# A change to a kernel

A Trainium2 kernel in raw Bass. Each change is traced through the code before it is run; then its result is given, and at the end why.

## The inputs

From the reference program:

~~~python
D_MODEL = 1024
BATCH = 1
SEQ = 256
DEPTH = 2
HEAD_DIM = 64
Q_BLOCK = 128
ROPE_THETA = 10000.0
NORM_EPS = 1e-6
NEG_INF = -1e30
MACARON_WEIGHT = 0.5
FFN_DIM = 2816
MEM_LEN = 256
XA_HEADS = 4
XA_HEAD_DIM = D_MODEL // XA_HEADS
MLA_HEADS = 4
MLA_Q_LORA = 192
MLA_KV_LORA = 128
MLA_NOPE_DIM = 64
MLA_ROPE_DIM = 32
MLA_V_DIM = 64
NSA_HEADS = 4
NSA_CMP_LEN = 32
NSA_CMP_STRIDE = 16
NSA_CMP_HIDDEN = 256
NSA_SEL_LEN = 64
NSA_SEL_BLOCKS = 8
NSA_SEL_Q_BLOCK = 64
NSA_WINDOW = 256
NSA_FORCE_SCORE = 1e4
FOX_HEADS = 4
S5_WIDTH = 256
S5_GROUP = 16
S5_GROUPS = S5_WIDTH // S5_GROUP
S5_STATE = 64
S5_DT_MIN = 1e-3
S5_DT_MAX = 1e-1
N_MIXERS = 4
GROUP_WIDTH = 256
MIX_WIDTH = N_MIXERS * GROUP_WIDTH
MLA_IN = MLA_Q_LORA + MLA_KV_LORA + MLA_ROPE_DIM
NSA_IN = NSA_HEADS * HEAD_DIM + 6 * HEAD_DIM + 3 * NSA_HEADS
FOX_IN = 3 * FOX_HEADS * HEAD_DIM + FOX_HEADS
S5_IN = S5_WIDTH
IN_WIDTH = MLA_IN + NSA_IN + FOX_IN + S5_IN
~~~

The reference program's inputs, by name, type and shape:

~~~text
x: float32 [1, 256, 1024]
mem: float32 [1, 256, 1024]
ffn1_pre_g: float32 [2, 1024]
ffn1_w_gate: float32 [2, 1024, 2816]
ffn1_w_up: float32 [2, 1024, 2816]
ffn1_w_down: float32 [2, 2816, 1024]
ffn1_post_g: float32 [2, 1024]
mix_pre_g: float32 [2, 1024]
mix_w_in: float32 [2, 1024, 2032]
mla_q_norm_g: float32 [2, 192]
mla_w_uq: float32 [2, 192, 384]
mla_kv_norm_g: float32 [2, 128]
mla_w_ukv: float32 [2, 128, 512]
nsa_cmp_pos: float32 [2, 2, 32, 64]
nsa_phi_w1: float32 [2, 2, 2048, 256]
nsa_phi_b1: float32 [2, 2, 256]
nsa_phi_w2: float32 [2, 2, 256, 64]
nsa_gate_b: float32 [2, 12]
fox_f_b: float32 [2, 4]
s5_lambda_re: float32 [2, 16, 64]
s5_lambda_im: float32 [2, 16, 64]
s5_log_dt: float32 [2, 16]
s5_b_re: float32 [2, 16, 64, 16]
s5_b_im: float32 [2, 16, 64, 16]
s5_c_re: float32 [2, 16, 16, 64]
s5_c_im: float32 [2, 16, 16, 64]
s5_d: float32 [2, 16, 16]
s5_glu_w: float32 [2, 256, 256]
s5_glu_b: float32 [2, 256]
mix_group_g: float32 [2, 4, 256]
mix_w_out: float32 [2, 1024, 1024]
mix_post_g: float32 [2, 1024]
xa_pre_g: float32 [2, 1024]
xa_mem_g: float32 [2, 1024]
xa_w_q: float32 [2, 1024, 1024]
xa_w_kv: float32 [2, 1024, 2048]
xa_w_o: float32 [2, 1024, 1024]
xa_post_g: float32 [2, 1024]
ffn2_pre_g: float32 [2, 1024]
ffn2_w_gate: float32 [2, 1024, 2816]
ffn2_w_up: float32 [2, 1024, 2816]
ffn2_w_down: float32 [2, 2816, 1024]
ffn2_post_g: float32 [2, 1024]
~~~

## The kernel

This version passes the check below. Parts that the changes do not touch are left out, as marked.

~~~python
from contextlib import ExitStack
import numpy as np
import concourse.bass as bass
from concourse import mybir
F32 = mybir.dt.float32
F32R = mybir.dt.float32r
ALU = mybir.AluOpType
ACT = mybir.ActivationFunctionType
AX = mybir.AxisListType
DEPTH, S, D, F = 2, 256, 1024, 2816
P = 128
TT = S // P
KT = D // P
UC = 256
UNIT = KT * UC
FU = F // UC
H, HD = 4, 64
MLA_D, MLA_R, MLA_Q, MLA_KV = 96, 32, 192, 128
QK_T = 96
# ... lines 20 to 27 left out
EPS = 1e-6
NEG = -1e30
GELU_A, GELU_S = 0.044715, 0.7978845608028654
I_CQ, I_CKV, I_KPE, I_NQ = 0, 192, 320, 352
I_KC, I_VC, I_KSL, I_VSL, I_KW, I_VW, I_G = 608, 672, 736, 800, 864, 928, 992
I_FQ, I_FK, I_FV, I_FF, I_S5, I_END = 1004, 1260, 1516, 1772, 1776, 2032
IN_UNITS = [[(I_S5, I_END)], [(I_CQ, I_CKV)], [(I_CKV, I_NQ)], [(I_NQ, I_KC)], [(I_KC, I_KW)],
            [(I_KW, I_FQ), (I_FF, I_S5)], [(I_FQ, I_FK)], [(I_FK, I_FV)], [(I_FV, I_FF)]]
N_IN = len(IN_UNITS)
IN_W = [sum(b - a for a, b in u) for u in IN_UNITS]
M_PHI = N_IN + 1
# ... lines 39 to 44 left out
SLOTS = 3
# ... lines 46 to 53 left out
SLOT_USES = [ffn_uses(0, s) + MID_N + ffn_uses(1, s) for s in range(SLOTS)]
SPLITS = [SLOT_USES[s] - sum(mid_slot(m) == s for m in PHI_M) for s in range(SLOTS)]
# ... lines 56 to 62 left out
C_GLUB, C_PHIB, C_QN, C_KVN = _cols(2), _cols(4), _cols(2), _cols(1)
C_LR, C_LI, C_LDT = (_cols(PAIRS) for _ in range(3))
C_POS, C_GB, C_FB = _cols(2 * CMP_KT), _cols(3 * H), _cols(H)
NCOL = _at
# ... lines 67 to 71 left out
K_ID, K_ONE, K_TRI, K_MASK = (_cols(P) for _ in range(4))
K_CNEG, K_C01 = _cols(TT * NC_CMP), _cols(TT * NC_CMP)
K_NCC, K_NSS, K_MCC, K_MSS = _cols(TT * HD), _cols(TT * HD), _cols(TT * MLA_R), _cols(TT * MLA_R)
K_MJ, K_MQ, K_HALF = _cols(CH + 1), _cols(NCH), _cols(3)
# ... lines 76 to 91 left out
    for cc, ss, dim in ((K_NCC, K_NSS, HD), (K_MCC, K_MSS, MLA_R)):
# ... lines 93 to 102 left out
def program(nc, x, memory, weights, cols, mats, post, consts, out, mem_scratch):
    ctx = ExitStack()
    with ctx:
        def sb(name, n, dt=F32):
            return ctx.enter_context(nc.sbuf_tensor(name, [P, n], dt))
        raw = [sb(f"raw{s}", UNIT) for s in range(SLOTS)]
        w_hi = [sb(f"w_hi{s}", UNIT, F32R) for s in range(SLOTS)]
        w_lo = [sb(f"w_lo{s}", UNIT, F32R) for s in range(SLOTS)]
# ... lines 111 to 115 left out
        work = sb("work", TT * D)
        gain = sb("gain", D)
        pcol = sb("pcol", NCOL)
        pmat = sb("pmat", NMAT)
        con = sb("con", NCONST)
        proj = sb("proj", TT * I_FV)
        mix_out = sb("mix_out", TT * 3 * 256)
# ... lines 123 to 126 left out
        nsa_q = sb("nsa_q", H * S)
# ... lines 128 to 133 left out
        PS = ctx.enter_context(nc.psum_tensor("PS", [P, 8 * 512], F32))
        def bank(b, n=1):
            return PS[:, b * 512:(b + n) * 512]
        def v3(ap_, how_, **kw):
            return ap_.rearrange(how_, **kw)
        ident = con[:, K_ID:K_ID + P]
# ... lines 140 to 142 left out
        h3 = v3(h[:, :], "p (t d) -> p t d", t=TT)
        w3 = v3(work[:, :], "p (t d) -> p t d", t=TT)
# ... lines 145 to 151 stand in the diff
        k_tok = v3(mix_out[:, TT * 384:TT * 768], "p (t h d) -> p t h d", t=TT, h=H)
        vm = v3(v_mla[:, :], "p (t h d) -> p t h d", t=TT, h=H)
        vf = v3(v_fox[:, :], "p (t h d) -> p t h d", t=TT, h=H)
# ... lines 155 to 157 left out
        qn = v3(nsa_q[:, :], "p (h s) -> p h s", h=H)
# ... lines 159 to 165 stand in the diff
        s_t0 = v3(zone[:, 2048:3072], "p (g r c) -> p g r c", g=PAIRS, r=CH)
# ... lines 167 to 183 left out
        rows_of_t = v3(PS[:, 4 * 512:], "p (k s) -> p k s", k=KT)
        y_ps = v3(PS[:, 0:4 * 512], "p (t d) -> p t d", t=TT)
# ... lines 186 to 194 left out
        flog = v3(sm(8), "p (t h) -> p t h", t=TT)
# ... lines 196 to 198 left out
        def stat(n):
            _t[0] += n
            assert _t[0] <= 160
            return st[:, _t[0] - n:_t[0]]
        NORMS = 10
        N_PF1, N_QF1, N_PM, N_MLA, N_GRP, N_QM, N_PX, N_QX, N_PF2, N_QF2 = range(NORMS)
        norm_w = [2] * NORMS
        RSTD = (0, 2, 4, 6, 7, 9, 11, 13, 15, 17)
# ... lines 207 to 212 stand in the diff
        s5_r = stat(TT)
        f_a, f_b2 = v3(stat(8), "p (t h) -> p t h", t=TT), v3(stat(8), "p (t h) -> p t h", t=TT)
# ... lines 215 to 218 left out
        sem, growth = {}, {}
        def signal(name, per_layer):
            sem[name], growth[name] = ctx.enter_context(nc.semaphore(name)), per_layer
# ... lines 222 to 225 left out
        raw_in = [signal(f"raw_in{s}", 16 * SLOT_USES[s]) for s in range(SLOTS)]
        hi_done = [signal(f"hi_done{s}", SPLITS[s]) for s in range(SLOTS)]
        split_done = [signal(f"split_done{s}", SPLITS[s]) for s in range(SLOTS)]
# ... lines 229 to 239 stand in the diff
                nsa_rope=1, nsa_v=1, nsa_t=1, nsa_kc=1, nsa_tc_act=1, nsa_tc_dve=1, blocks_done=1,
# ... lines 241 to 245 left out
                att_s=4, att_max=4, att_exp=4, att_t=4, att_tc_act=4, att_tc_dve=4, att_pv=4, att_out=4,
# ... lines 247 to 253 stand in the diff
        s_con = ctx.enter_context(nc.semaphore("con_in"))
        x_in = [ctx.enter_context(nc.semaphore(f"x_in{t}")) for t in range(TT)]
# ... lines 256 to 259 left out
        out_stored = ctx.enter_context(nc.semaphore("out_stored"))
        b_one, b_ss, b_var, b_rstd, b_xn, b_t, b_tc = (ctx.enter_context(nc.semaphore(n)) for n in (
            "start_ones", "start_ss", "start_var", "start_rstd", "start_xn", "start_t", "start_tc"))
        class Engine:
            def __init__(self, eng, name, l):
                self.e, self.name, self.l, self.k = eng, name, l, 0
            def at(self, name, n):
                return sem[name], self.l * growth[name] + n + CREDIT.get(name, 0)
            def step(self, ins):
                ins.then_inc(own[self.name], 1)
                self.k += 1
                self.e.wait_ge(own[self.name], self.l * own_steps[self.name] + self.k)
                if self.name == "pool":
                    self.e.sem_inc(pool_held)
            def end(self):
                assert self.name not in own_steps or self.k == own_steps[self.name], (self.name, self.k)
        def mid(m):
            s = mid_slot(m)
            n = ffn_uses(0, s) + sum(mid_slot(q) == s for q in range(m))
            return s, n, n - sum(mid_slot(q) == s and q < m for q in PHI_M)
        def ffn_base(f):
            at = [(s, f * (ffn_uses(0, s) + MID_N), f * (SPLITS[s] - ffn_uses(1, s))) for s in FFN_SLOTS[f]]
            (g, n, ns) = at[0]
            return [*at[:3], (g, n + FU, ns + FU)]
        FILL = [0, 8, 16, 24, 32, 40, 44]
        FI_F1, FI_MIX, FI_MEM, FI_MO, FI_XA, FI_XO, FI_F2 = range(7)
# ... lines 286 to 291 stand in the diff
        HALO = (MLA_D, HD, HD, HD + 1)
# ... lines 293 to 303 left out
        x_f = v3(x_hi[:, :].bitcast(F32), "p (k s) -> p k s", k=KT)
        hid_f = hid_hi[:, :].bitcast(F32)
        w_f = [w[:, :].bitcast(F32) for w in w_hi]
        block = ctx.enter_context(nc.Block())
        @block.sync
        def _(sp):
# ... lines 310 to 313 left out
            for l in range(DEPTH):
# ... lines 315 to 337 left out
                for m in range(N_MID):
                    s, n, ns = mid(m)
                    if m - SLOTS in PHI_M:
                        sp.wait_ge(*E.at(unit_done[s], n))
                    else:
                        sp.wait_ge(*E.at(split_done[s], ns))
# ... lines 344 to 352 stand in the diff
            for name in sorted(CREDIT):
                pool.sem_inc(sem[name], CREDIT[name])
# ... lines 355 to 357 left out
            pool.wait_ge(s_con, 16)
            half = con[:, K_HALF:K_HALF + 1]
# ... lines 360 to 372 stand in the diff
                    h_ = half if len(ss_.shape) == 2 else half.unsqueeze(2)
                    g.tensor_tensor(rstd_, ss_, h_.to_broadcast(list(ss_.shape)), ALU.pow).then_inc(sem["rstd_done"], 1)
                def tt(o, a, b, op):
                    E.step(g.tensor_tensor(o, a, b, op))
                def ts(o, a, s1, op0, s2=None, op1=ALU.bypass):
                    E.step(g.tensor_scalar(o, a, s1, s2, op0, op1))
                def reduce_angle(a, k, t):
                    ts(k, a, 0.15915494309189535, ALU.mult)
                    ts(k, k, 12582912.0, ALU.add)
                    ts(k, k, 12582912.0, ALU.subtract)
# ... lines 383 to 389 stand in the diff
                    pool.wait_ge(s_pmat, 16)
                LR, LI = pcol[:, C_LR:C_LR + PAIRS], pcol[:, C_LI:C_LI + PAIRS]
                pool.wait_ge(*E.at("dt_done", 1))
                pool.sem_inc(pool_held)
# ... lines 394 to 465 left out
                for q, src in enumerate((brw, biw)):
                    ts(v3(zone[:, q * 1024:(q + 1) * 1024], "p (g j c) -> p g j c", g=PAIRS, j=CH), src, 1.0, ALU.mult)
                ts(v3(rope_t[:, 0:NCH], "p (g q) -> p g q", g=1), v3(q01, "p (g q) -> p g q", g=1), 1.0, ALU.mult)
                tt(s_mag, bc(r4, 2, NCH), bc(rope_t[:, 0:NCH], 1, PAIRS), ALU.mult)
# ... lines 470 to 477 stand in the diff
                pool.tensor_copy(vn[:, 0, :, 0:HD], pr3[:, :, I_VSL:I_VSL + HD])
                pool.tensor_copy(vn[:, 1, :, 0:HD], pr3[:, :, I_VW:I_VW + HD]).then_inc(sem["nsa_v"], 1)
                pool.wait_ge(*E.at("nsa_v", 1))
                pool.sem_inc(pool_held)
# ... lines 482 to 485 left out
                pool.sem_inc(pool_held)
                pool.wait_ge(*E.at("s5_var", 1))
                pool.sem_inc(pool_held)
# ... lines 489 to 543 stand in the diff
                        split(d_, d - 1 + i, ds - 1 + i)
                        act.wait_ge(*E.at(unit_done[d_], d - 1 + i))
                        act.wait_ge(*E.at("hid_done", f * FU + i))
# ... lines 547 to 554 stand in the diff
                    _, (u_, u, _), _, (z_, z, zs) = ffn_base(f)
                    split(z_, z, zs)
                    act.wait_ge(*E.at(unit_done[u_], u + FU))
# ... lines 558 to 572 stand in the diff
                    act.wait_ge(s_mem, 16)
                    for t in range(TT):
                        i = a.activation((mix_out, qk_a)[t][:, 0:D], mem3[:, t], ACT.Square, accum_out=ss[N_QM][:, t:t + 1])
# ... lines 576 to 594 left out
                with act.Fori(FU // 2, FU - 1) as i:
                    ffn_piece(0, i, False)
                    act.wait_ge(s_con, 16)
                ffn_piece(0, FU - 1, True)
                ffn_tail(0)
# ... lines 600 to 625 stand in the diff
                for j in range(2):
# ... lines 627 to 629 left out
                i.then_inc(sem["proj_done"], 1)
# ... lines 631 to 635 left out
                for q, (lo, w) in enumerate(((I_CQ, MLA_Q), (I_CKV, MLA_KV))):
                    for t in range(TT):
                        at = q * 2 * MLA_Q + t * w
                        i = a.activation(nsa_q[:, at:at + w], pr3[:, t, lo:lo + w], ACT.Square,
                                         accum_out=ss[N_MLA][:, 2 * q + t:2 * q + t + 1])
                i.then_inc(sem["mla_sq"], 1)
# ... lines 642 to 644 left out
                                 ACT.Copy).then_inc(sem["s5_lb_act"], 1)
# ... lines 646 to 654 left out
                for k in range(2):
                    a.activation(cq_t[0:QK_T, k], bank(6)[0:QK_T, k * S:(k + 1) * S], ACT.Copy,
                                 scale=pcol[0:QK_T, C_QN + k:C_QN + k + 1])
# ... lines 658 to 722 left out
                                     scale=pcol[:, C_MEM + k:C_MEM + k + 1]).then_inc(sem["x_hi_done"], 1)
# ... lines 724 to 775 left out
                    i.then_inc(sem["grp_sq"], 1)
# ... lines 777 to 786 left out
                        a.activation(xh3[:, k], rows_of_t[:, k], ACT.Copy, scale=pcol[:, C_GRP + k:C_GRP + k + 1]).then_inc(sem["x_hi_done"], 1)
                act.wait_ge(*E.at("s5_out", 1))
                for k in (6, 7):
                    a.activation(xh3[:, k], s_out[:, k - 6], ACT.Copy).then_inc(sem["x_hi_done"], 1)
# ... lines 791 to 793 left out
                    mixer_hi(MO_ORDER[2 * n_ + 2:2 * n_ + 4])
# ... lines 795 to 808 stand in the diff
                def xa_out(q):
                    act.wait_ge(*E.at("xo", q + 1))
                    a.activation(work[:, q * 512:(q + 1) * 512], bank(q % 2), ACT.Copy).then_inc(sem["xoc"], 1)
                for q in range(4):
                    m = M_Q + q
                    split_mid(m + 2)
                    s, n, _ = mid(m)
# ... lines 816 to 823 left out
                    a.activation(x_hi[:, q * 512:(q + 1) * 512], work[:, q * 512:(q + 1) * 512], ACT.Copy).then_inc(sem["x_hi_done"], 1)
# ... lines 825 to 831 left out
                split_mid(32)
# ... lines 833 to 840 stand in the diff
                act.dma_start(pmat[:, :], mats[l + 1]).then_inc(sem["pmat_in"], 16)
                ffn_piece(1, 0, False)
                with act.Fori(1, FU - 1) as i:
                    ffn_piece(1, i, False)
# ... lines 845 to 850 stand in the diff
                act.wait_ge(s_con, 16)
        @block.vector
# ... lines 853 to 859 stand in the diff
                    return v.scalar_tensor_tensor(out=o, in0=x_, scalar=s_, in1=y_, op0=op0, op1=op1)
                def split(s, ns, w=UC):
# ... lines 862 to 867 stand in the diff
                def variance(parts):
# ... lines 869 to 896 stand in the diff
                        split(d_, ds - 1 + i)
                        dve.wait_ge(*E.at("hid_hi_done", f * FU + i))
# ... lines 899 to 922 stand in the diff
                    dve.wait_ge(b_rstd, 1)
                    for t in range(TT):
                        v.tensor_scalar(mem3[:, t], mem3[:, t], rstd[N_QM][:, t:t + 1], None, ALU.mult).then_inc(b_xn, 1)
                ffn_piece(0, 0, False)
                with dve.Fori(1, FU - 1) as i:
                    ffn_piece(0, i, False)
                    dve.wait_ge(s_con, 16)
                ffn_piece(0, FU - 1, True)
# ... lines 931 to 940 stand in the diff
# ... lines 941 to 943 left out
                i.then_inc(sem["s5_u_dve"], 1)
# ... lines 945 to 955 left out
                v.tensor_copy(zone[:, 1024:2048], bank(6, 2)).then_inc(sem["s5_lb_dve"], 1)
                tt(k_ps[:, :, 0:C2], k_ps[:, :, 0:C2], v3(pmat[:, W_D:W_D + PAIRS * C2], "p (g c) -> p g c",
                                                                g=PAIRS), ALU.add).then_inc(sem["s5_kd"], 1)
# ... lines 959 to 1081 left out
                            x_f[:, k], ALU.mult, ALU.subtract).then_inc(sem["x_split"], 1)
# ... lines 1083 to 1177 left out
                        i.then_inc(sem["x_split"], 1)
# ... lines 1179 to 1188 left out
                mixer_lo(3)
# ... lines 1190 to 1202 stand in the diff
                    p_ = v3(probs[:, (q % 2) * 512:(q % 2 + 1) * 512], "p (t s) -> p t s", t=TT)
# ... lines 1204 to 1216 left out
                for q in range(4):
                    dve.wait_ge(*E.at("x_hi_done", FILL[FI_XO] + q + 1))
                    tt(x_lo[:, q * 512:(q + 1) * 512], work[:, q * 512:(q + 1) * 512],
                           x_hi[:, q * 512:(q + 1) * 512].bitcast(F32), ALU.subtract).then_inc(sem["x_split"], 1)
                split_mid(31)
                split_mid(32)
# ... lines 1223 to 1229 stand in the diff
                with dve.Fori(1, FU - 1) as i:
                    ffn_piece(1, i, False)
# ... lines 1232 to 1237 stand in the diff
        @block.tensor
        def _(pe):
            t_ = nc.tensor
            pe.wait_ge(s_con, 16)
            pe.wait_ge(b_one, 1)
            for l in range(DEPTH):
                E = Engine(pe, "pe", l)
                def mm(o, a_, b_, first, last):
                    return t_.matmul(o, a_, b_, start=first, stop=last)
# ... lines 1247 to 1253 left out
                def unit_feature(s, n, ns, o, fill=None):
# ... lines 1255 to 1262 stand in the diff
                    i.then_inc(sem[unit_done[s]], 1)
                def unit_tokens(s, n, ns, o, w, fill=None):
                    pe.wait_ge(*E.at(split_done[s], ns + 1))
# ... lines 1266 to 1271 left out
                    i.then_inc(sem[unit_done[s]], 1)
                def unit_rows(s, ns, tiles, first, last, between=None):
                    pe.wait_ge(*E.at(split_done[s], ns + 1))
# ... lines 1275 to 1304 stand in the diff
                    (g_, g, gs), (u_, u, us), _, _ = ffn_base(f)
# ... lines 1306 to 1311 stand in the diff
                    d_, _, ds = ffn_base(f)[2]
                    if last:
# ... lines 1314 to 1325 left out
                def ffn(f):
# ... lines 1327 to 1333 left out
                    with pe.Fori(2, FU) as i:
                        ffn_up(f, i)
# ... lines 1336 to 1343 stand in the diff
                def token_unit(m, fill=None):
                    s, n, ns = mid(m)
                    if m >= 2:
                        pe.wait_ge(*E.at("proj_done", m - 1))
# ... lines 1348 to 1358 stand in the diff
                                         s_w[q][:, g].rearrange("p j c -> p (j c)"), ident)
                i.then_inc(sem["s5_t"], 1)
                pe.wait_ge(*E.at("s5_u_dve", 1))
# ... lines 1362 to 1366 left out
                i.then_inc(sem["s5_k"], 1)
# ... lines 1368 to 1667 left out
        at = l * N_UNITS
# ... lines 1669 to 1749 left out
~~~

## The check

Each version is built for the chip and then run in the instruction-level simulator with its race detector on. The run must end, and the outputs must be finite and agree with the reference within bounds. A version can fail by a data race, a semaphore race, a deadlock, NaN or inf, wrong values, a read of memory that it has not written, or a refusal by the build. The simulator fills memory that was never written with NaN and refuses most reads of bytes that still belong to an earlier tile.

## Change 1, to the kernel above

~~~diff
--- before.py
+++ after.py
@@ -145,7 +145,7 @@
         mem3 = v3(zone[:, 0:TT * D], "p (t d) -> p t d", t=TT)
         xh3 = v3(x_hi[:, :], "p (k s) -> p k s", k=KT)
         xl3 = v3(x_lo[:, :], "p (k s) -> p k s", k=KT)
-        y_sq_rows = [mix_out[:, 0:D], proj[:, 0:D]]
+        y_sq_rows = v3(proj[:, 0:TT * D], "p (t d) -> p t d", t=TT)
         pr3 = v3(proj[:, :], "p (t n) -> p t n", t=TT)
         mo = v3(mix_out[:, :], "p (t m h d) -> p t m h d", t=TT, m=3, h=H)
         q_tok = v3(mix_out[:, 0:TT * 384], "p (t h d) -> p t h d", t=TT, h=H)
@@ -159,7 +159,9 @@
         kn = v3(nsa_k[:, :], "p (b s) -> p b s", b=2)
         kc = v3(kc2[:, :], "p (j s) -> p j s", j=2)
         bl = v3(zone[:, 7696:8176], "p (j k n) -> p j k n", j=2, k=CMP_KT)
-        f_th, f_t, f_hid = work[:, 0:512], work[:, 512:1024], work[:, 1024:1536]
+        f_th, f_t, f_hid, f_g = (work[:, i * 512:(i + 1) * 512] for i in range(4))
+        row_r = nsa_q[:, 768:1024]
+        row_r2 = row_r.unsqueeze(1).to_broadcast([P, 2, S])
         s_w = [v3(qk_a[:, i * 1024:(i + 1) * 1024], "p (g j c) -> p g j c", g=PAIRS, j=CH) for i in range(2)]
         s_lb = v3(zone[:, 0:2048], "p (i g n) -> p i g n", i=2, g=PAIRS)
         s_b4 = [v3(zone[:, i * 1024:(i + 1) * 1024], "p (g n) -> p g n", g=PAIRS) for i in range(2)]
@@ -207,6 +209,8 @@
         norm_w[N_MLA], norm_w[N_GRP] = 4, 6
         ss = [stat(w) for w in norm_w]
         rstd = [stat(w) for w in norm_w]
+        ss_y = [stat(2 * TT) for _ in range(4)]
+        ss_eps = [stat(TT) for _ in range(4)]
         def grp(a, lo, hi, every=1):
             return v3(a[N_GRP], "p (t q) -> p t q", t=TT)[:, :, lo:hi:every]
         mx, nb, rc, cumt = (stat(8) for _ in range(4))
@@ -229,11 +233,11 @@
         unit_done = [signal(f"unit_done{s}", SLOT_USES[s]) for s in range(SLOTS)]
         for name, n in dict(
                 pcol_in=16, pmat_in=16, gain_in=64, mem_in=16,
-                y_half=4, y_sq=8, h_sq=8, mla_sq=1, grp_sq=2, var_done=3, rstd_done=19, xn_ready=8, xn_half=8, xt_ready=16,
-                x_hi_done=52, x_split=52, h_done=8,
-                tanh_done=2 * FU, gated=2 * FU, hid_done=2 * FU, hid_hi_done=2 * FU, hid_split=2 * FU,
+                y_part=12, y_sq=16, h_sq=8, mla_sq=1, grp_sq=2, var_done=3, rstd_done=19, xt_ready=32, row_scale=3, row_scale_kept=3,
+                x_hi_done=52, x_split=52, h_done=16,
+                scaled=2 * FU, tanh_done=2 * FU, gated=2 * FU, gate_out=2 * FU, hid_done=2 * FU, hid_hi_done=2 * FU, hid_split=2 * FU,
                 dt_done=1, expo_ready=1, ang_ready=1, trig_done=1, s5_c_done=1, s5_w_done=1,
-                proj_done=N_IN, s5_u_dve=1, s5_t=1, s5_lb_act=1, s5_lb_dve=1, s5_k=1, s5_kd=1,
+                proj_done=N_IN, s5_us=1, s5_u_dve=1, s5_t=1, s5_lb_act=1, s5_lb_dve=1, s5_k=1, s5_kd=1,
                 s5_t0_act=1, s5_t0_dve=1, s5_v=1, s5_x=1, s5_y=1, s5_yc=1, s5_ga=1, s5_th=1, s5_g=1,
                 s5_sc_act=1, s5_sc_dve=1, s5_z=1, s5_zt=1, s5_sq=1, s5_ss=1, s5_var=1, s5_rstd=1, s5_rstd_all=1, s5_out=1,
                 mla_xn=1, mla_t1=1, mla_t1c=1, mla_qkv=1, mla_nope=1, mla_tok=1, mla_t2=1, mla_qt=1, mla_kt=1,
@@ -247,7 +251,7 @@
                 grp_xn=2, grp_t=3, xkv_done=8, xq_done=4, xs=4, xmax=4, xexp=4, xp=4, xt=4, xtc=4, xo=4, xoc=4,
         ).items():
             signal(name, n)
-        CREDIT = {"hid_done": 1, "gated": 1, **{n: 1 for n in unit_done + split_done}, "h_done": 2}
+        CREDIT = {"hid_done": 1, "gated": 1, **{n: 1 for n in unit_done + split_done}, "h_done": 4}
         own = {e: ctx.enter_context(nc.semaphore(f"{e}_order")) for e in ("act", "dve", "pool")}
         own_steps = {"act": 1, "dve": 65, "pool": 88}
         pool_held = ctx.enter_context(nc.semaphore("pool_held"))
@@ -286,6 +290,10 @@
         MO_ORDER = [6, 7, 0, 1, 4, 5, 2, 3]
         PRE = [(N_PF1, FI_F1, C_FFN1), (N_PM, FI_MIX, C_MIX), (N_PX, FI_XA, C_XA), (N_PF2, FI_F2, C_FFN2)]
         POST = [N_QF1, N_QM, N_QX, N_QF2]
+        H_SCALE = (1, 1, 16, 1)
+        ROW_BANK = [(4, 5, 6, 7, 0, 1, 2, 3), (0, 4, 5, 6, 7, 1, 2, 3), (4, 5, 6, 7, 0, 1, 2, 3), (4, 5, 6, 7, 0, 1, 2, 3)]
+        def row_tile(p, k):
+            return bank(ROW_BANK[p][k])[:, 0:S]
         Y_DONE = [(unit_done[s_], n_ + 1) for s_, n_, _ in (ffn_base(0)[3], mid(M_OUT + 3), mid(M_O + 3), ffn_base(1)[3])]
         SCALE = {0: MLA_D ** -0.5, 1: HD ** -0.5, 2: HD ** -0.5, 3: HD ** -0.5}
         POS = (0, 2, 3, 1)
@@ -344,9 +352,11 @@
                     load(s, 3 * FU + m)
                 ffn_loads(1)
             for t in range(TT):
-                sp.wait_ge(sem["h_done"], DEPTH * growth["h_done"] + CREDIT["h_done"] - (TT - 1 - t))
-                sp.dma_start(out[t * P:(t + 1) * P, :], h3[:, t]).then_inc(out_stored, 16)
-            sp.wait_ge(out_stored, 16 * TT)
+                for q in range(2):
+                    sp.wait_ge(sem["h_done"], DEPTH * growth["h_done"] + CREDIT["h_done"] - 4 + 2 * t + q + 1)
+                    sp.dma_start(out[t * P:(t + 1) * P, q * 512:(q + 1) * 512],
+                                 h3[:, t, q * 512:(q + 1) * 512]).then_inc(out_stored, 16)
+            sp.wait_ge(out_stored, 32 * TT)
         @block.gpsimd
         def _(pool):
             g = nc.gpsimd
@@ -360,13 +370,22 @@
             minus1 = con[:, K_HALF + 1:K_HALF + 2]
             for l in range(DEPTH):
                 E = Engine(pool, "pool", l)
-                def row_rstd(n, name, at):
-                    for t in range(TT):
-                        pool.wait_ge(*E.at(name, at + t + 1))
+                def row_rstd(p):
+                    n = PRE[p][0]
+                    for t in range(TT):
+                        pool.wait_ge(*E.at("h_sq", 2 * p + t + 1))
                         pool.sem_inc(pool_held)
                         c_ = slice(t, t + 1)
-                        ts(ss[n][:, c_], ss[n][:, c_], EPS, ALU.add)
+                        ts(ss[n][:, c_], ss[n][:, c_], EPS * H_SCALE[p] ** 2, ALU.add)
                         g.tensor_tensor(rstd[n][:, c_], ss[n][:, c_], half, ALU.pow).then_inc(sem["rstd_done"], 1)
+                def y_rstd(q):
+                    n = POST[q]
+                    for t in range(TT):
+                        c_ = slice(t, t + 1)
+                        pool.wait_ge(*E.at("y_sq", 4 * q + 2 * t + 2))
+                        pool.sem_inc(pool_held)
+                        ts(ss_eps[q][:, c_], ss_y[q][:, 2 * t:2 * t + 1], ss_y[q][:, 2 * t + 1:2 * t + 2], ALU.add, EPS, ALU.add)
+                        g.tensor_tensor(rstd[n][:, c_], ss_eps[q][:, c_], half, ALU.pow).then_inc(sem["rstd_done"], 1)
                 def norm_rstd(k, ss_, rstd_):
                     pool.wait_ge(*E.at("var_done", k + 1))
                     pool.sem_inc(pool_held)
@@ -383,7 +402,7 @@
                     for part in (6.28125, 1.9350051879882812e-3, 3.0199159819567e-7):
                         ts(t, k, part, ALU.mult)
                         tt(a, a, t, ALU.subtract)
-                row_rstd(N_PF1, "h_sq", 0)
+                row_rstd(0)
                 if l == 0:
                     pool.wait_ge(b_var, 1)
                     g.tensor_tensor(rstd[N_QM], ss[N_QM], half.to_broadcast([P, 2]), ALU.pow).then_inc(b_rstd, 1)
@@ -470,8 +489,8 @@
                 pool.memset(s_x[0][:, :, 0:1], 0.0)
                 pool.memset(s_x[1][:, :, 0:1], 0.0)
                 pool.memset(s_t0, 0.0).then_inc(sem["s5_w_done"], 1)
-                row_rstd(N_QF1, "y_sq", 0)
-                row_rstd(N_PM, "h_sq", 2)
+                y_rstd(0)
+                row_rstd(1)
                 norm_rstd(0, ss[N_MLA], rstd[N_MLA])
                 pool.wait_ge(*E.at("proj_done", 6))
                 pool.sem_inc(pool_held)
@@ -489,55 +508,54 @@
                 g.tensor_tensor(s5_r, s5_r, half.to_broadcast([P, TT]), ALU.pow).then_inc(sem["s5_rstd"], 1)
                 norm_rstd(1, grp(ss, 0, 3, 2), grp(rstd, 0, 3, 2))
                 norm_rstd(2, grp(ss, 1, 2), grp(rstd, 1, 2))
-                row_rstd(N_QM, "y_sq", 2)
-                row_rstd(N_PX, "h_sq", 4)
-                row_rstd(N_QX, "y_sq", 4)
-                row_rstd(N_PF2, "h_sq", 6)
-                row_rstd(N_QF2, "y_sq", 6)
+                y_rstd(1)
+                row_rstd(2)
+                y_rstd(2)
+                row_rstd(3)
+                y_rstd(3)
                 E.end()
         @block.scalar
         def _(act):
             a = nc.scalar
             act.wait_ge(s_con, 16)
             for l in range(DEPTH):
-                E = Engine(act, "act", l)
+                E, N = Engine(act, "act", l), Engine(act, "act", l + 1)
                 def split(s, n, ns, w=UC):
                     act.wait_ge(*E.at(unit_done[s], n))
                     act.wait_ge(*E.at(raw_in[s], n * 16 + 16))
                     o, i = (v3(x_[:, :], "p (k n) -> p k n", n=UC)[:, :, 0:w] for x_ in (w_hi[s], raw[s]))
                     a.activation(o, i, ACT.Copy).then_inc(sem[hi_done[s]], 1)
+                def next_split(s):
+                    act.wait_ge(*N.at(unit_done[s], 0))
+                    act.wait_ge(*N.at(raw_in[s], 16))
+                    a.activation(w_hi[s][:, :], raw[s][:, :], ACT.Copy).then_inc(sem[hi_done[s]], 1)
                 def split_mid(m):
                     s, n, ns = mid(m)
                     split(s, n, ns, IN_W[m] if m < N_IN else UC)
                 def y_squares(q):
                     for t in range(TT):
-                        if t == 0:
-                            act.wait_ge(*E.at("y_half", q + 1))
-                        else:
-                            act.wait_ge(*E.at(*Y_DONE[q]))
-                        if q == 0 and t == 1:
-                            act.wait_ge(*E.at("s5_w_done", 1))
-                        a.activation(y_sq_rows[t], y_ps[:, t], ACT.Square, scale=D ** -0.5,
-                                     accum_out=ss[POST[q]][:, t:t + 1]).then_inc(sem["y_sq"], 1)
-                def h_squares(p):
+                        for j in range(2):
+                            if t + j < TT:
+                                act.wait_ge(*E.at("y_part", 3 * q + 2 * t + j + 1))
+                            else:
+                                act.wait_ge(*E.at(*Y_DONE[q]))
+                            if q == 0 and t + j == 0:
+                                act.wait_ge(*E.at("s5_w_done", 1))
+                            c_ = slice(j * 512, (j + 1) * 512)
+                            a.activation(y_sq_rows[:, t, c_], y_ps[:, t, c_], ACT.Square, scale=D ** -0.5,
+                                         accum_out=ss_y[q][:, 2 * t + j:2 * t + j + 1]).then_inc(sem["y_sq"], 1)
+                def h_square(p, t):
                     n = PRE[p][0]
-                    def half_normed(t):
-                        act.wait_ge(*E.at("rstd_done", RSTD[n] + t + 1))
-                        a.activation(w3[:, t, D // 2:], h3[:, t, D // 2:], ACT.Copy,
-                                     scale=rstd[n][:, t:t + 1]).then_inc(sem["xn_half"], 1)
-                    for t in range(TT):
-                        if l == 0 and p == 0:
-                            act.wait_ge(x_in[t], 16)
-                        act.wait_ge(*E.at("h_done", 2 * p - (TT - 1 - t)))
-                        a.activation(w3[:, t], h3[:, t], ACT.Square, scale=D ** -0.5,
-                                     accum_out=ss[n][:, t:t + 1]).then_inc(sem["h_sq"], 1)
-                        half_normed(t)
+                    if l == 0 and p == 0:
+                        act.wait_ge(x_in[t], 16)
+                    act.wait_ge(*E.at("h_done", 4 * p - 2 * (TT - 1 - t)))
+                    a.activation(w3[:, t], h3[:, t], ACT.Square, scale=H_SCALE[p] * D ** -0.5,
+                                 accum_out=ss[n][:, t:t + 1]).then_inc(sem["h_sq"], 1)
                 def fill_hi(p):
                     n, fi, gc = PRE[p]
                     for k in range(KT):
-                        if k % 2 == 0:
-                            act.wait_ge(*E.at("xt_ready", 4 * p + k // 2 + 1))
-                        a.activation(xh3[:, k], rows_of_t[:, k], ACT.Copy, scale=pcol[:, gc + k:gc + k + 1]).then_inc(sem["x_hi_done"], 1)
+                        act.wait_ge(*E.at("xt_ready", 8 * p + k + 1))
+                        a.activation(xh3[:, k], row_tile(p, k), ACT.Copy, scale=pcol[:, gc + k:gc + k + 1]).then_inc(sem["x_hi_done"], 1)
                 def ffn_piece(f, i, last):
                     (g_, g, gs), (u_, u, us), (d_, d, ds), _ = ffn_base(f)
                     if not isinstance(i, int) or i > 0:
@@ -547,8 +565,8 @@
                         a.activation(hid_hi[:, :], f_hid, ACT.Copy).then_inc(sem["hid_hi_done"], 1)
                     if not last:
                         split(g_, g + 1 + i, gs + 1 + i)
-                    act.wait_ge(*E.at(unit_done[g_], g + 1 + i))
-                    a.activation(f_th, bank(4), ACT.Tanh, scale=0.5).then_inc(sem["tanh_done"], 1)
+                    act.wait_ge(*E.at("scaled", f * FU + 1 + i))
+                    a.activation(f_th, f_g, ACT.Tanh, scale=0.5).then_inc(sem["tanh_done"], 1)
                     if not last:
                         split(u_, u + 1 + i, us + 1 + i)
                 def ffn_tail(f):
@@ -558,15 +576,17 @@
                     act.wait_ge(*E.at("hid_done", f * FU + FU))
                     a.activation(x_hi[:, 0:2 * S], f_hid, ACT.Copy).then_inc(sem["hid_hi_done"], 1)
                 def load_gain(n):
-                    act.wait_ge(*E.at("h_done", 2 * n))
+                    act.wait_ge(*E.at("h_done", 4 * n))
                     act.dma_start(gain[:, :], post[l * 4 + n].unsqueeze(0).to_broadcast([P, D])) \
                        .then_inc(sem["gain_in"], 16)
-                h_squares(0)
+                h_square(0, 0)
                 if l == 0:
                     act.wait_ge(s_first, 16)
-                split(0, 0, 0)
+                    split(0, 0, 0)
                 fill_hi(0)
-                split(1, 0, 0)
+                h_square(0, 1)
+                if l == 0:
+                    split(1, 0, 0)
                 load_gain(0)
                 a.activation(dt_, pcol[:, C_LDT:C_LDT + PAIRS], ACT.Exp).then_inc(sem["dt_done"], 1)
                 if l == 0:
@@ -600,26 +620,27 @@
                 split_mid(0)
                 split_mid(1)
                 y_squares(0)
-                h_squares(1)
+                h_square(1, 0)
                 fill_hi(1)
+                h_square(1, 1)
                 load_gain(1)
                 def evac(m):
                     s, n, _ = mid(m)
                     act.wait_ge(*E.at(unit_done[s], n + 1))
                     src = v3(bank(m % 2), "p (t n) -> p t n", t=TT)
-                    if m == 5:
-                        a.activation(pr3[:, :, I_KW:I_FQ], src[:, :, 0:I_FQ - I_KW], ACT.Copy)
-                        i = a.activation(flog, src[:, :, I_FQ - I_KW:I_FQ - I_KW + H], ACT.Copy)
-                    elif m == 8:
-                        i = a.activation(vf[:, :, :, 0:HD], v3(bank(m % 2), "p (t h d) -> p t h d", t=TT, h=H),
-                                         ACT.Copy)
-                    else:
-                        (lo, hi), = IN_UNITS[m]
-                        i = a.activation(pr3[:, :, lo:hi], src[:, :, 0:hi - lo], ACT.Copy)
+                    for t in range(TT):
+                        r_ = rstd[N_PM][:, t:t + 1]
+                        if m == 5:
+                            a.activation(pr3[:, t, I_KW:I_FQ], src[:, t, 0:I_FQ - I_KW], ACT.Copy, scale=r_)
+                            i = a.activation(flog[:, t], src[:, t, I_FQ - I_KW:I_FQ - I_KW + H], ACT.Copy, scale=r_)
+                        elif m == 8:
+                            i = a.activation(vf[:, t, :, 0:HD], v3(src[:, t], "p (h d) -> p h d", h=H), ACT.Copy, scale=r_)
+                        else:
+                            (lo, hi), = IN_UNITS[m]
+                            i = a.activation(pr3[:, t, lo:hi], src[:, t, 0:hi - lo], ACT.Copy, scale=r_)
                     i.then_inc(sem["proj_done"], 1)
                 split_mid(2)
-                s, n, _ = mid(0)
-                act.wait_ge(*E.at(unit_done[s], n + 1))
+                act.wait_ge(*E.at("s5_us", 1))
                 act.wait_ge(*E.at("s5_w_done", 1))
                 u_ps = v3(bank(0), "p (i q r) -> p i q r", i=2, r=CH)
                 u_to = v3(s_u.rearrange("p g q -> p (g q)"), "p (i a q) -> p a i q", i=2, a=4)
@@ -795,14 +816,15 @@
                 for m in range(21, 25):
                     split_mid(m + 2)
                 y_squares(1)
-                h_squares(2)
+                h_square(2, 0)
                 fill_hi(2)
+                h_square(2, 1)
                 load_gain(2)
                 def xa_exp(q):
                     act.wait_ge(*E.at("xmax", q + 1))
                     for t in range(TT):
                         i = a.activation(probs[:, (q % 2) * 512 + t * S:(q % 2) * 512 + (t + 1) * S],
-                                         bank(6 + q % 2)[:, t * S:(t + 1) * S], ACT.Exp, scale=256 ** -0.5,
+                                         bank(6 + q % 2)[:, t * S:(t + 1) * S], ACT.Exp, scale=rstd[N_PX][:, t:t + 1],
                                          bias=nb[:, 2 * q + t:2 * q + t + 1],
                                          accum_out=rc[:, 2 * q + t:2 * q + t + 1])
                     i.then_inc(sem["xexp"], 1)
@@ -833,8 +855,9 @@
                 split(*ffn_base(1)[0])
                 split(*ffn_base(1)[1])
                 y_squares(2)
-                h_squares(3)
+                h_square(3, 0)
                 fill_hi(3)
+                h_square(3, 1)
                 load_gain(3)
                 act.wait_ge(*E.at("x_split", FILL[FI_F2] + KT))
                 act.dma_start(pcol[:, :], cols[l + 1]).then_inc(sem["pcol_in"], 16)
@@ -845,6 +868,9 @@
                     act.wait_ge(s_con, 16)
                 ffn_piece(1, FU - 1, True)
                 ffn_tail(1)
+                if l + 1 < DEPTH:
+                    next_split(0)
+                    next_split(1)
                 y_squares(3)
                 act.wait_ge(*E.at("pcol_in", 16))
                 act.wait_ge(*E.at("pmat_in", 16))
@@ -853,7 +879,7 @@
         def _(dve):
             v = nc.vector
             for l in range(DEPTH):
-                E = Engine(dve, "dve", l)
+                E, N = Engine(dve, "dve", l), Engine(dve, "dve", l + 1)
                 def tt(o, x_, y_, op):
                     return v.tensor_tensor(o, x_, y_, op)
                 def stt(o, x_, s_, y_, op0, op1):
@@ -862,6 +888,9 @@
                     dve.wait_ge(*E.at(hi_done[s], ns + 1))
                     o, i, j = (v3(x_, "p (k n) -> p k n", n=UC)[:, :, 0:w] for x_ in (w_lo[s][:, :], raw[s][:, :], w_f[s]))
                     tt(o, i, j, ALU.subtract).then_inc(sem[split_done[s]], 1)
+                def next_split(s):
+                    dve.wait_ge(*N.at(hi_done[s], 1))
+                    tt(w_lo[s][:, :], raw[s][:, :], w_f[s], ALU.subtract).then_inc(sem[split_done[s]], 1)
                 def split_mid(m):
                     s, n, ns = mid(m)
                     split(s, ns, IN_W[m] if m < N_IN else UC)
@@ -869,28 +898,31 @@
                     for a_, w in parts:
                         i = v.tensor_scalar(a_, a_, 1.0 / w, EPS, ALU.mult, ALU.add)
                     i.then_inc(sem["var_done"], 1)
-                def normed_rows(p):
-                    n = PRE[p][0]
-                    for t in range(TT):
-                        dve.wait_ge(*E.at("rstd_done", RSTD[n] + t + 1))
-                        v.tensor_scalar(w3[:, t, 0:D // 2], h3[:, t, 0:D // 2], rstd[n][:, t:t + 1], None,
-                                        ALU.mult).then_inc(sem["xn_ready"], 1)
+                def keep_row_scale(q):
+                    dve.wait_ge(*E.at("row_scale", q + 1))
+                    v.tensor_copy(row_r, bank(6)[:, 0:S]).then_inc(sem["row_scale_kept"], 1)
+                    dve.wait_ge(*E.at("row_scale_kept", q + 1))
                 def fill_lo(p):
                     n, fi, gc = PRE[p]
                     for k in range(KT):
-                        if k % 2 == 0:
-                            dve.wait_ge(*E.at("x_hi_done", FILL[fi] + k + 2))
-                        stt(xl3[:, k], rows_of_t[:, k], pcol[:, gc + k:gc + k + 1], x_f[:, k],
+                        dve.wait_ge(*E.at("x_hi_done", FILL[fi] + k + 1))
+                        stt(xl3[:, k], row_tile(p, k), pcol[:, gc + k:gc + k + 1], x_f[:, k],
                                 ALU.mult, ALU.subtract).then_inc(sem["x_split"], 1)
                 def post_norm(q, weight):
                     n = POST[q]
                     dve.wait_ge(*E.at("gain_in", 16 * (q + 1)))
                     for t in range(TT):
-                        dve.wait_ge(*E.at("y_sq", 2 * q + t + 1))
-                        E.step(stt(w3[:, t], y_ps[:, t], weight, gain[:, :], ALU.mult, ALU.mult))
+                        for j in range(2):
+                            dve.wait_ge(*E.at("y_sq", 4 * q + 2 * t + j + 1))
+                            c_ = slice(j * 512, (j + 1) * 512)
+                            i = stt(w3[:, t, c_], y_ps[:, t, c_], weight, gain[:, c_], ALU.mult, ALU.mult)
+                        E.step(i)
                         dve.wait_ge(*E.at("rstd_done", RSTD[n] + t + 1))
-                        stt(h3[:, t], w3[:, t], rstd[n][:, t:t + 1], h3[:, t], ALU.mult, ALU.add).then_inc(sem["h_done"], 1)
-                    dve.wait_ge(*E.at("h_done", 2 * q + 2))
+                        for j in range(2):
+                            c_ = slice(j * 512, (j + 1) * 512)
+                            stt(h3[:, t, c_], w3[:, t, c_], rstd[n][:, t:t + 1], h3[:, t, c_],
+                                ALU.mult, ALU.add).then_inc(sem["h_done"], 1)
+                    dve.wait_ge(*E.at("h_done", 4 * q + 4))
                 def ffn_piece(f, i, last):
                     (g_, g, gs), (u_, u, us), (d_, d, ds), (z_, _, zs) = ffn_base(f)
                     if not isinstance(i, int) or i > 0:
@@ -899,24 +931,33 @@
                         tt(hid_lo[:, :], f_hid, hid_f, ALU.subtract).then_inc(sem["hid_split"], 1)
                     if not last:
                         split(g_, gs + 1 + i)
-                    dve.wait_ge(*E.at("tanh_done", f * FU + 1 + i))
-                    stt(f_t, f_th, 1.0, bank(4), ALU.add, ALU.mult).then_inc(sem["gated"], 1)
+                    dve.wait_ge(*E.at(unit_done[g_], g + 1 + i))
+                    if isinstance(i, int) and i == 0:
+                        keep_row_scale(2 * f)
+                    f_g2, f_t2 = (v3(x_, "p (j s) -> p j s", j=2) for x_ in (f_g, f_t))
+                    tt(f_g2, v3(bank(4), "p (j s) -> p j s", j=2), row_r2, ALU.mult).then_inc(sem["scaled"], 1)
+                    dve.wait_ge(*E.at("scaled", f * FU + 1 + i))
+                    stt(f_t2, f_g2, 0.5, row_r2, ALU.mult, ALU.mult).then_inc(sem["gated"], 1)
                     if last:
                         split(z_, zs)
                     dve.wait_ge(*E.at("gated", f * FU + 1 + i))
+                    dve.wait_ge(*E.at("tanh_done", f * FU + 1 + i))
+                    stt(f_g, f_th, 1.0, f_t, ALU.add, ALU.mult).then_inc(sem["gate_out"], 1)
+                    dve.wait_ge(*E.at("gate_out", f * FU + 1 + i))
                     dve.wait_ge(*E.at(unit_done[u_], u + 1 + i))
                     if not isinstance(i, int) or i > 0:
                         dve.wait_ge(*E.at("hid_split", f * FU + i))
-                    stt(f_hid, f_t, 0.5, bank(5), ALU.mult, ALU.mult).then_inc(sem["hid_done"], 1)
+                    tt(f_hid, f_g, bank(5), ALU.mult).then_inc(sem["hid_done"], 1)
                     if not last:
                         split(u_, us + 1 + i)
                 def ffn_tail(f):
                     dve.wait_ge(*E.at("hid_hi_done", f * FU + FU))
                     tt(x_lo[:, 0:2 * S], f_hid, x_hi[:, 0:2 * S].bitcast(F32), ALU.subtract).then_inc(sem["hid_split"], 1)
-                normed_rows(0)
-                split(0, 0)
+                if l == 0:
+                    split(0, 0)
                 fill_lo(0)
-                split(1, 0)
+                if l == 0:
+                    split(1, 0)
                 if l == 0:
                     dve.wait_ge(b_ss, 1)
                     v.tensor_scalar(ss[N_QM], ss[N_QM], 1.0 / D, EPS, ALU.mult, ALU.add).then_inc(b_var, 1)
@@ -931,10 +972,14 @@
                 ffn_tail(0)
                 split_mid(0)
                 post_norm(0, 0.5)
-                normed_rows(1)
                 fill_lo(1)
                 split_mid(1)
                 split_mid(2)
+                s, n, _ = mid(0)
+                dve.wait_ge(*E.at(unit_done[s], n + 1))
+                keep_row_scale(1)
+                u_in = v3(bank(0), "p (i s) -> p i s", i=2)
+                tt(u_in, u_in, row_r2, ALU.mult).then_inc(sem["s5_us"], 1)
                 dve.wait_ge(*E.at("proj_done", 1))
                 u_ps = v3(bank(0), "p (i q r) -> p i q r", i=2, r=CH)
                 u_to = v3(s_u.rearrange("p g q -> p (g q)"), "p (i a q) -> p a i q", i=2, a=4)
@@ -1190,13 +1235,14 @@
                 for m in range(21, 24):
                     split_mid(m + 2)
                 post_norm(1, 1.0)
-                normed_rows(2)
                 fill_lo(2)
                 split_mid(26)
                 def xa_max(q):
+                    if q == 0:
+                        dve.wait_ge(*E.at("rstd_done", RSTD[N_PX] + 2))
                     dve.wait_ge(*E.at("xs", q + 1))
                     E.step(v.reduce_max(mx[:, 2 * q:2 * q + 2], v3(bank(6 + q % 2), "p (t s) -> p t s", t=TT), AX.X))
-                    v.tensor_scalar(nb[:, 2 * q:2 * q + 2], mx[:, 2 * q:2 * q + 2], -256 ** -0.5, None, ALU.mult).then_inc(sem["xmax"], 1)
+                    stt(nb[:, 2 * q:2 * q + 2], mx[:, 2 * q:2 * q + 2], -1.0, rstd[N_PX], ALU.mult, ALU.mult).then_inc(sem["xmax"], 1)
                 def xa_probs(q):
                     dve.wait_ge(*E.at("xexp", q + 1))
                     E.step(v.reciprocal(rc[:, 2 * q:2 * q + 2], rc[:, 2 * q:2 * q + 2]))
@@ -1223,7 +1269,6 @@
                 (s, _, ns), (s_up, _, ns_up) = ffn_base(1)[:2]
                 split(s, ns)
                 post_norm(2, 1.0)
-                normed_rows(3)
                 fill_lo(3)
                 split(s_up, ns_up)
                 ffn_piece(1, 0, False)
@@ -1232,6 +1277,9 @@
                     dve.wait_ge(s_con, 16)
                 ffn_piece(1, FU - 1, True)
                 ffn_tail(1)
+                if l + 1 < DEPTH:
+                    next_split(0)
+                    next_split(1)
                 post_norm(3, 0.5)
                 dve.wait_ge(s_con, 16)
                 E.end()
@@ -1255,8 +1303,8 @@
                     pe.wait_ge(*E.at(split_done[s], ns + 1))
                     for j in range(2):
                         for k in range(KT):
-                            if fill is not None and j == 0 and k % 2 == 0:
-                                pe.wait_ge(*E.at("x_split", FILL[fill] + k + 2))
+                            if fill is not None and j == 0:
+                                pe.wait_ge(*E.at("x_split", FILL[fill] + k + 1))
                             i = three([((w_hi[s][:, k * UC + j * P:k * UC + (j + 1) * P],
                                          w_lo[s][:, k * UC + j * P:k * UC + (j + 1) * P]), (xh3[:, k], xl3[:, k]))],
                                       o[:, j * S:(j + 1) * S], k == 0, k == KT - 1)
@@ -1275,30 +1323,49 @@
                     for t in range(TT):
                         if t == 1 and between:
                             between()
-                        for j, (xh, xl) in enumerate(tiles):
-                            ah, al = xh[:, t * P:(t + 1) * P], xl[:, t * P:(t + 1) * P]
-                            o = [y_ps[:, t, q * 512:(q + 1) * 512] for q in range(2)]
+                        o = [y_ps[:, t, q * 512:(q + 1) * 512] for q in range(2)]
+                        def tile(j, qs):
+                            ah, al = (x_[:, t * P:(t + 1) * P] for x_ in tiles[j])
                             wh, wl = ([w[s][:, j * D + q * 512:j * D + (q + 1) * 512] for q in range(2)]
                                       for w in (w_hi, w_lo))
-                            for q in range(2):
+                            for q in qs:
                                 mm(o[q], ah, wh[q], first and j == 0, False)
                                 mm(o[q], ah, wl[q], False, False)
+                            for q in qs:
+                                i = mm(o[q], al, wh[q], False, last and j == 1)
+                            return i
+                        if last:
                             for q in range(2):
-                                i = mm(o[q], al, wh[q], False, last and j == 1)
-                        if last and t == 0:
-                            i.then_inc(sem["y_half"], 1)
+                                tile(0, [q])
+                                i = tile(1, [q])
+                                if t + q < TT:
+                                    i.then_inc(sem["y_part"], 1)
+                        else:
+                            tile(0, range(2))
+                            i = tile(1, range(2))
                     i.then_inc(sem[unit_done[s]], 1)
                 def rows_transposed(p):
-                    for t in range(TT):
-                        pe.wait_ge(s_con, 16)
-                        pe.wait_ge(*E.at("xn_ready", 2 * p + t + 1))
-                        for k in range(KT):
-                            if k == KT // 2:
+                    def tile(t, k):
+                        return t_.transpose(row_tile(p, k)[:, t * P:(t + 1) * P], h3[:, t, k * P:(k + 1) * P], ident)
+                    for t in range(TT):
+                        if l == 0 and p == 0:
+                            pe.wait_ge(x_in[t], 16)
+                        for k in range(KT if t else 6):
+                            if k % 4 == 0 and (k == 0 or t == 1):
                                 pe.wait_ge(s_con, 16)
-                                pe.wait_ge(*E.at("xn_half", 2 * p + t + 1))
-                            i = t_.transpose(rows_of_t[:, k, t * P:(t + 1) * P], w3[:, t, k * P:(k + 1) * P], ident)
-                            if t == TT - 1 and k % 2 == 1:
+                                pe.wait_ge(*E.at("h_done", 4 * p - 3 + 2 * t + (k // 4 if t else 1)))
+                            if t == 1 and k >= 6:
+                                tile(0, k)
+                            i = tile(t, k)
+                            if t == TT - 1:
                                 i.then_inc(sem["xt_ready"], 1)
+                def row_scale(p):
+                    n = PRE[p][0]
+                    pe.wait_ge(s_con, 16)
+                    pe.wait_ge(*E.at("rstd_done", RSTD[n] + 2))
+                    for t in range(TT):
+                        i = mm(bank(6)[:, t * P:(t + 1) * P], rstd[n][:, t:t + 1].to_broadcast([P, P]), ident, True, True)
+                    i.then_inc(sem["row_scale"], 1)
                 last_hid_tiles = [(xh3[:, j], xl3[:, j]) for j in range(2)]
                 hid_tiles = [(hid_hi[:, j * S:(j + 1) * S], hid_lo[:, j * S:(j + 1) * S]) for j in range(2)]
                 def ffn_up(f, i):
@@ -1306,6 +1373,8 @@
                     fill = (FI_F1, FI_F2)[f] if isinstance(i, int) and i == 0 else None
                     pe.wait_ge(*E.at("gated", f * FU + i))
                     unit_feature(g_, g + i, gs + i, bank(4), fill)
+                    if fill is not None:
+                        row_scale(3 * f)
                     pe.wait_ge(*E.at("hid_done", f * FU + i))
                     unit_feature(u_, u + i, us + i, bank(5))
                 def ffn_down(f, i, first, last):
@@ -1336,8 +1405,6 @@
                         ffn_down(f, i - 1, False, False)
                         pe.wait_ge(s_con, 16)
                     ffn_down(f, FU - 1, False, True)
-                pe.wait_ge(s_con, 16)
-                pe.wait_ge(*E.at("h_done", 0))
                 rows_transposed(0)
                 ffn(0)
                 rows_transposed(1)
@@ -1348,11 +1415,12 @@
                     unit_tokens(s, n, ns, bank(m % 2), IN_W[m], fill)
                 s, n, ns = mid(0)
                 unit_feature(s, n, ns, bank(0), FI_MIX)
+                row_scale(1)
                 token_unit(1)
                 pe.wait_ge(s_con, 16)
                 pe.wait_ge(*E.at("s5_w_done", 1))
                 pe.wait_ge(s_con, 16)
-                pe.wait_ge(*E.at("x_split", FILL[FI_MIX] + KT))
+                pe.wait_ge(*E.at("row_scale_kept", 2))
                 for q in range(2):
                     for g in range(PAIRS):
                         i = t_.transpose(bank(4 + 2 * q + g // 4)[:, (g % 4) * P:(g % 4 + 1) * P],
~~~

### Trace

1. Hunks in order.
- `y_sq_rows` moves wholly into `proj[:, 0:2048]`.
- New `f_g` = `work[:, 1536:2048]`; `row_r` = `nsa_q[:, 768:1024]`.
- New stats `ss_y` (4×4), `ss_eps` (4×2).
- Semaphore growths: `y_part` 12, `y_sq` 16, `xt_ready` 32, `row_scale` 3, `row_scale_kept` 3, `h_done` 16, `scaled`, `gate_out`, `s5_us`; credit of `h_done` 4.
- `H_SCALE`, `ROW_BANK`, `row_tile`: one PSUM bank per k.
- Output stored in four halves.
- Pool: `row_rstd(p)`, `y_rstd(q)`.
- ACT: `next_split`, halved `y_squares`, `h_square`, `fill_hi` from `row_tile`, Tanh of `f_g`, `evac` and `xa_exp` scaled by rstd, wait on `s5_us`.
- DVE: `next_split`, `keep_row_scale` (bank 6), halved `post_norm`, new gate chain, in-place scale of bank 0, `normed_rows` removed.
- PE: reordered last `unit_rows`, transposes of raw `h3`, `row_scale` into bank 6, wait `x_split` replaced by `row_scale_kept`.

2. Counts. `y_part`: `t + q < TT` holds for (0,0), (0,1), (1,0): 3 × 4 = 12. ACT waits `3q+2t+j+1` = 3q+1, +2, +3. `h_done`: 4 per `post_norm`, 16. With credit 4, `h_square` t=0 waits `4p-2`, t=1 waits `4p`; `post_norm(p-1)` makes increments 4p-3 to 4p, t=0 first. Final stores wait 32+4-4+1..4 = 33..36, the last four. Pool steps: old 8 `row_rstd` × 2 `ts` = 16; new 4×2 + 4×2 = 16, so 88 stands. DVE `post_norm` keeps one `E.step` per t, so 65 stands. `rstd_done` order is unchanged. `row_scale` comes at FFN 0, mixer, FFN 1; `keep_row_scale(0)`, `(1)`, `(2)` wait for 1, 2, 3. All agree.

3. Stats. Printed: 26+26 for `ss`/`rstd`, 24 new, 32, 2, 16 = 126 of 160. Lines 215 to 218 are left out, so the total cannot be formed.

4. Does `rows_transposed` write a bank that another engine is still on? For p = 0, 2, 3, t=0 writes banks 4,5,6,7,0,1 after `h_done` `4p-2`. Banks 0,1 are `y_ps[:, 0]`, read by DVE before that increment, behind `y_sq`. At t=1, k=0 waits `4p-1`; DVE has by then read banks 2,3 in the `E.step(i)` pair, and k=6,7 write banks 2,3 after `4p`. `h3[:, 1, 0:512]` is the half signalled by `4p-1`. `xt_ready` k follows the last write of bank k; ACT then reads it, DVE waits `x_hi_done` k+1. PE, ACT and DVE take each bank in turn. In the last `unit_rows`, ACT reads bank 0 while PE writes bank 1, and so on; DVE waits `y_sq` per bank.

5. `row_scale` writes bank 6 with `start=True` twice on disjoint columns. The Trainium skill, "PSUM — Partial Sum Buffer", states that a first matmul clears bits and not data; nothing accumulates here, so both halves survive. Bank 6 held row tile k=2 (or k=3 at p=1); `unit_feature` with `fill` has waited `x_split` through k=7 first. `rstd_done` `RSTD[n]+2` covers both columns. The broadcast lhsT keeps dim 0 and steps 0 along the row; the Trainium skill does not say whether the build takes that, which stays a small risk.

6. Values. out[m,s] = rstd[s], so `row_r` scales token columns. `f_g` = r·g, `f_t` = 0.5·r²·g_raw, then (tanh+1)·`f_t`·u_raw = silu(rg)·(r·u). For p=2 the sum is 256·(mean+eps), so rstd = r/16, which carries `256 ** -0.5`; `nb` = -max·rstd matches the Exp scale. These hold.

7. FFN chain. DVE rewrites `f_g` after `tanh_done`. PE rewrites bank 4 after `gated`, which follows `scaled`. Next trip's write of `f_g` follows `gate_out` and the `f_hid` read on DVE. Bank 5 at i=0 follows the `fill` waits. Is `f_g` overwritten while ACT's `h_square(p, 1)` writes `w3[:, 1]`? `keep_row_scale` waits `row_scale`, behind `rstd_done`, behind `h_sq`; closed. `post_norm`'s writes of `w3` follow `y_sq`.

8. Who orders `rstd[N_PM]` for ACT in `evac`? `half_normed` and its `rstd_done` wait are gone. ACT waits `s5_us`, which DVE raises after `keep_row_scale(1)`, behind `row_scale` 2, behind `rstd_done` 6. `xa_exp` waits `xmax`, behind `rstd_done` `RSTD[N_PX]+2`. Both are chained.

9. Bank 0 in the mixer: PE's `unit_feature`, DVE in-place after `unit_done`, ACT after `s5_us`, DVE copy after `proj_done` 1. Bank 1 is row tile k=5, done before. The s5 transposes use banks 4 to 7 after `row_scale_kept` 2, which follows DVE's read of bank 6 and, through `row_scale`, all `x_split` waits.

10. `row_r` in `nsa_q`. `mla_sq` scratch writes `at = q*384 + t*w`: 0, 192, 384, 512, ending at 640, below 768. `row_r` is last read at `s5_us`; `qn` is written later, from projections that ACT evacuates after `s5_us`. `keep_row_scale(2)` comes after cross-attention; the NSA readers sit in left-out lines.

11. `y_sq_rows` moved. t=0 now writes `proj[0:1024]`, t=1 `proj[1024:2048]`; `proj` has 2×1516 columns. The `s5_w_done` wait moved to the first write at q=0. At q=1, is Pool's `nsa_v` read of `pr3` ordered? `y_part` follows the output projection of the mixers, which consumes `vn`. The halves are disjoint, and writes at different q are separated by waits on `h_done`.

12. ACT's `h_square(p, t)` writes `w3[:, t]` after `h_done` showing DVE read it. `xa_out` writes `work` later on ACT; q=2,3 overlap `w3[:, 1]`, and `xo` follows `xexp`, `xmax`, `rstd_done`, `h_sq`. Ordered. `load_gain(n)` waits `4n`, after DVE's gain reads.

13. `next_split(0)`, `(1)` before `y_squares(3)`. Can it deadlock? ACT waits `N.at(unit_done[s], 0)`, all uses of slot s in layer l, credit included as in the old `split(s, 0, 0)`. If s is the slot `z_` of the last down unit, `ffn_tail` has already split it and signalled `hid_hi_done`; DVE's `ffn_tail` precedes its `next_split`. PE finishes without `y_squares`. The load for `raw_in` waits on `split_done` in lines left out. Increment counts per layer are unchanged in order. ACT's write of `w_hi` follows PE's `unit_done`; DVE's `w_lo` write follows `hi_done`.

14. Removed PE wait `h_done` 0 is replaced by waits 4p-2 to 4p inside `rows_transposed`; layer 0 adds `x_in[t]`. `fill_hi` writes `xh3[:, 0:2]`, read by the last down unit; `xt_ready` comes from later PE instructions. `fill_hi(0)` at l=0 keeps `s_first` ahead of the `pcol` read; DVE's `fill_lo` inherits it through `x_hi_done`. `h_square(p,1)` after `fill_hi` blocks nothing: PE's transposes need only DVE, and `row_scale` waits on Pool, which waits on ACT alone. Later `post_norm` writes of `h3` follow `y_sq` on ACT. `y_rstd` uses one pointer scalar and `E.step` before the pow.

15. Weighing. No printed line shows a fault; counts, banks and algebra agree. The riskiest new access is PE's transposes into banks 0 to 3 while `post_norm` still runs, closed by the `h_done` wait `4 * p - 3 + 2 * t + (k // 4 if t else 1)`. Residual risks are the broadcast lhsT, the stat total, and orderings in left-out lines. The forecast is a pass.

Verdict before the run: it passes the check (chance of passing: 66 in 100).

### Result

The version passed the check. It also gave the right result on a Trainium2 chip.

## Why change 1 passed

A near version failed with a data race:

~~~text
PsumBankConflict: PSUM bank conflict (core 0): Activation READ(PS) and the earlier PE WRITE(PS) both use PSUM bank 4, partitions 0-31, and nothing orders them: the earlier instruction is PE instruction #10 and engine Activation is only synchronized with PE instructions through #9.
Prior Instruction I-3754 :  PE Matmult out=[dt.float32@PS_set+2432:[[4096, 128], [1, 128]]] in=[dt.float32@con_set:[[1028, 128], [1, 128]], dt.float32@h_set+1152:[[2048, 128], [1, 128]]] start_tensor_calc=True stop_tensor_calc=True is_transpose=True tile_size=(128, 128) tile_position=(0, 0)  update:S[xt_ready]++1
[cut]
~~~

From that version to this one (the hunks that bear on the fault; one other is left out):

~~~diff
--- before.py
+++ after.py
@@ -292,4 +292,7 @@
         POST = [N_QF1, N_QM, N_QX, N_QF2]
         H_SCALE = (1, 1, 16, 1)
+        ROW_BANK = [(4, 5, 6, 7, 0, 1, 2, 3), (0, 4, 5, 6, 7, 1, 2, 3), (4, 5, 6, 7, 0, 1, 2, 3), (4, 5, 6, 7, 0, 1, 2, 3)]
+        def row_tile(p, k):
+            return bank(ROW_BANK[p][k])[:, 0:S]
         Y_DONE = [(unit_done[s_], n_ + 1) for s_, n_, _ in (ffn_base(0)[3], mid(M_OUT + 3), mid(M_O + 3), ffn_base(1)[3])]
         SCALE = {0: MLA_D ** -0.5, 1: HD ** -0.5, 2: HD ** -0.5, 3: HD ** -0.5}
@@ -553,5 +556,5 @@
                     for k in range(KT):
                         act.wait_ge(*E.at("xt_ready", 8 * p + k + 1))
-                        a.activation(xh3[:, k], rows_of_t[:, k], ACT.Copy, scale=pcol[:, gc + k:gc + k + 1]).then_inc(sem["x_hi_done"], 1)
+                        a.activation(xh3[:, k], row_tile(p, k), ACT.Copy, scale=pcol[:, gc + k:gc + k + 1]).then_inc(sem["x_hi_done"], 1)
                 def ffn_piece(f, i, last):
                     (g_, g, gs), (u_, u, us), (d_, d, ds), _ = ffn_base(f)
@@ -904,5 +907,5 @@
                     for k in range(KT):
                         dve.wait_ge(*E.at("x_hi_done", FILL[fi] + k + 1))
-                        stt(xl3[:, k], rows_of_t[:, k], pcol[:, gc + k:gc + k + 1], x_f[:, k],
+                        stt(xl3[:, k], row_tile(p, k), pcol[:, gc + k:gc + k + 1], x_f[:, k],
                                 ALU.mult, ALU.subtract).then_inc(sem["x_split"], 1)
                 def post_norm(q, weight):
@@ -1343,12 +1346,16 @@
                     i.then_inc(sem[unit_done[s]], 1)
                 def rows_transposed(p):
+                    def tile(t, k):
+                        return t_.transpose(row_tile(p, k)[:, t * P:(t + 1) * P], h3[:, t, k * P:(k + 1) * P], ident)
                     for t in range(TT):
                         if l == 0 and p == 0:
                             pe.wait_ge(x_in[t], 16)
-                        for k in range(KT):
+                        for k in range(KT if t else 6):
                             if k % 4 == 0 and (k == 0 or t == 1):
                                 pe.wait_ge(s_con, 16)
                                 pe.wait_ge(*E.at("h_done", 4 * p - 3 + 2 * t + (k // 4 if t else 1)))
-                            i = t_.transpose(rows_of_t[:, k, t * P:(t + 1) * P], h3[:, t, k * P:(k + 1) * P], ident)
+                            if t == 1 and k >= 6:
+                                tile(0, k)
+                            i = tile(t, k)
                             if t == TT - 1:
                                 i.then_inc(sem["xt_ready"], 1)
~~~

The most fragile place is the handover of the transposed rows. The change signals `xt_ready` once per k, and `fill_hi` waits `8 * p + k + 1` before each read. `row_tile(p, k)` returns `bank(ROW_BANK[p][k])[:, 0:S]`, and each row of `ROW_BANK` holds eight different banks. The increment for k rides on `tile(1, k)`, the last write to that bank, so ACT reads a bank PE has left while PE fills the next.

The near version used `rows_of_t`: 2048 columns from bank 4, 256 per k, so k=0 and k=1 share bank 4. Its message fits: I-3754 writes `PS_set+2432` (2048 + 256 + 128) from `h_set+1152` (1024 + 128), which is t=1, k=1 and PE instruction #10 (eight transposes for t=0, then two). ACT is synchronized through #9 only, the k=0 signal. The ACT instruction is cut from the message; the printed waits identify it as `fill_hi`'s k=0 read, since the k=1 read of bank 4 waits for the `xt_ready` increment that #10 itself carries. The original kernel also used `rows_of_t`, protected by signalling at `k % 2 == 1`, once per bank.

The rule comes from the Trainium skill, "PSUM — Partial Sum Buffer": two engines on one bank and quadrant collide even at different addresses. The message agrees. The near version on a chip: not run.

Banks 2 and 3 hold `y_ps[:, 1]`, so `range(KT if t else 6)` defers `tile(0, 6)` and `tile(0, 7)` behind later `h_done` waits.

The trace in hindsight. Step 4 decided it: one bank per k, with `xt_ready` k after that bank's last write. The count in step 2 is right: "ACT waits `3q+2t+j+1` = 3q+1, +2, +3"; that holds for (0,0), (0,1), (1,0), which give 3q+1, 3q+2, 3q+3, so the recount confirms it. Step 6 writes both "g" and "g_raw" for the unscaled gate in bank 4; `f_t` is 0.5·r·(r·g), so the product is right.

The pass settles the broadcast lhsT (step 5) and the stat total (step 3, 126 printed). Steps 10, 11, 12 and 13 leaned on left-out lines: the NSA readers of `nsa_q`, the use of `vn`, the `xo` chain, the `raw_in` loads. The race detector flagged none of them.

To carry over. When a change makes PE signal PSUM results at a finer grain, map each signalled piece to its 512-column bank and check that the reader's wait covers PE's last write to that bank, not only to the columns it reads.
